# A change to a kernel

A Trainium2 kernel in Tile. Each change is traced through the code before it is run; then its result is given, and at the end why.

## The inputs

From the reference program:

~~~python
D_MODEL = 1024
BATCH = 1
SEQ = 256
DEPTH = 4
N_MIXERS = 3
HEAD_DIM = 64
PLE_DIM = 256
D_FF = 4 * D_MODEL
NORM_EPS = 1e-6
NEG_INF = -1e30
Q_BLOCK = 128
REL_BUCKETS = 32
REL_MAX_DIST = 128
REL_HEADS = D_MODEL // HEAD_DIM
DA_HEADS = D_MODEL // (2 * HEAD_DIM)
DA_IN = 3 * D_MODEL
NSA_HEADS = D_MODEL // HEAD_DIM
NSA_KV_GROUPS = 4
NSA_GROUP_SIZE = NSA_HEADS // NSA_KV_GROUPS
NSA_CMP_LEN = 32
NSA_CMP_STRIDE = 16
NSA_CMP_HIDDEN = 256
NSA_SEL_LEN = 64
NSA_TOP_N = 16
NSA_WINDOW = 512
NSA_Q_CHUNK = 64
NSA_FORCE_SCORE = 1e4
NSA_KV_DIM = NSA_KV_GROUPS * HEAD_DIM
NSA_IN = NSA_HEADS * HEAD_DIM + 6 * NSA_KV_DIM + 3 * NSA_HEADS
FOX_HEADS = D_MODEL // HEAD_DIM
FOX_IN = 3 * D_MODEL + FOX_HEADS
N_DA = (DEPTH + 2) // 3
N_NSA = (DEPTH + 1) // 3
N_FOX = DEPTH // 3
kernel_name = 'hybrid_diff_nsa_fox_trunk'
_drawn_inputs = setup_inputs
def setup_inputs(seed: int = 0) -> dict:
    key = jax.random.key(seed)
    ks = list(jax.random.split(key, 24))
    def nrm(i, shape, scale):
        return jax.random.normal(ks[i], shape, jnp.float32) * scale
    D = D_MODEL
    return {
        'x': nrm(0, (BATCH, SEQ, D), 1.0),
        'p': nrm(1, (DEPTH, BATCH, SEQ, PLE_DIM), 1.0),
        'rel_bias': nrm(2, (REL_BUCKETS, REL_HEADS), 0.5),
        'norm_g': 1.0 + nrm(3, (DEPTH, 4, D), 0.02),
        'mlp_w1': nrm(4, (DEPTH, D, D_FF), D ** -0.5),
        'mlp_w2': nrm(5, (DEPTH, D_FF, D), D_FF ** -0.5),
        'ple_w': nrm(6, (DEPTH, PLE_DIM, D), PLE_DIM ** -0.5),
        'ple_gate_w': nrm(7, (DEPTH, D, D), D ** -0.5),
        'da_w_in': nrm(8, (N_DA, D, DA_IN), D ** -0.5),
        'da_lambda': nrm(9, (N_DA, 4, HEAD_DIM), 0.1),
        'da_subln': 1.0 + nrm(10, (N_DA, 2 * HEAD_DIM), 0.02),
        'da_w_out': nrm(11, (N_DA, D, D), D ** -0.5),
        'nsa_w_in': nrm(12, (N_NSA, D, NSA_IN), D ** -0.5),
        'nsa_cmp_pe': nrm(13, (N_NSA, 2, NSA_CMP_LEN, HEAD_DIM), 0.1),
        'nsa_cmp_w1': nrm(14, (N_NSA, 2, NSA_CMP_LEN * HEAD_DIM, NSA_CMP_HIDDEN), (NSA_CMP_LEN * HEAD_DIM) ** -0.5),
        'nsa_cmp_w2': nrm(15, (N_NSA, 2, NSA_CMP_HIDDEN, HEAD_DIM), NSA_CMP_HIDDEN ** -0.5),
        'nsa_w_out': nrm(16, (N_NSA, D, D), D ** -0.5),
        'fox_w_in': nrm(17, (N_FOX, D, FOX_IN), D ** -0.5),
        'fox_b_f': 3.0 + nrm(18, (N_FOX, FOX_HEADS), 1.0),
        'fox_w_out': nrm(19, (N_FOX, D, D), D ** -0.5),
    }
def setup_inputs(seed=0):
    import zlib
    import numpy as np
    out = dict(_drawn_inputs(seed))
    spreads = {}
    factors = {}
    for name, (base, spread) in spreads.items():
        noise = np.random.default_rng([zlib.crc32(name.encode()), seed]).standard_normal(out[name].shape)
        drawn = base * np.exp(spread * noise) if base else spread * noise
        out[name] = __import__('jax').numpy.asarray(drawn.astype(out[name].dtype))
    for name, factor in factors.items():
        out[name] = (out[name] * factor).astype(out[name].dtype)
    return out
~~~

## The kernel

This version passes the check below. Parts that the changes do not touch are left out, as marked.

~~~python
import math
from contextlib import ExitStack
import numpy as np
import concourse.bass as bass
import concourse.tile as tile
from concourse import mybir
from concourse.masks import make_identity
from concourse._compat import with_exitstack
F32 = mybir.dt.float32
F32R = mybir.dt.float32r
BF16 = mybir.dt.bfloat16
AF = mybir.ActivationFunctionType
ALU = mybir.AluOpType
AX = mybir.AxisListType
P = 128
D = 1024
S = 256
DEPTH = 4
KD = D // P
HD = 64
NH = 16
FF = 4096
PLE = 256
EPS = 1e-6
BIG = 1.0e30
NCMP = 15
SKEW = 384
# ... lines 28 to 47 left out
class Trunk:
    def __init__(self, ctx, tc, a):
        self.tc, self.nc, self.a = tc, tc.nc, a
        self.sb = ctx.enter_context(tc.tile_pool(name="sb", bufs=1))
        self.ps = ctx.enter_context(tc.tile_pool(name="ps", bufs=1, space=bass.MemoryType.PSUM))
        self.dr = ctx.enter_context(tc.tile_pool(name="dr", bufs=1, space=bass.MemoryType.DRAM))
        self.n = 0
    def t(self, shape, tag, bufs=1, dt=F32):
        self.n += 1
        return self.sb.tile(shape, dt, tag=tag, bufs=bufs, name=f"{tag}_{self.n}")
    def acc(self):
        self.n += 1
        return self.ps.tile([P, 2, 512], F32, tag="acc", bufs=2, name=f"acc_{self.n}")
    def wk(self):
        self.n += 1
        return self.ps.tile([P, 512], F32, tag="wk", bufs=2, name=f"wk_{self.n}")
    def pj(self):
        self.n += 1
        return self.ps.tile([P, 512], F32, tag="pj", bufs=2, name=f"pj_{self.n}")
    def big(self, dt=F32R):
        return self.t([P, KD, S], "big", 4, dt)
    def s4(self, shape, dt=F32):
        return self.t(shape, "s4", 8, dt)
    def m2(self, shape, dt=F32):
        return self.t(shape, "m2", 5, dt)
    def small(self, shape):
        return self.t(shape, "small", 24)
    def mid(self, shape):
        return self.t(shape, "mid", 7)
    def raw(self, src, shape):
        w = self.t([P] + shape, "raw", 3)
        dst = w if len(shape) == 2 else w.rearrange("p (k g) r d -> p k (g r d)", g=2)
        self.nc.sync.dma_start(dst, src)
        return w
    def split(self, w, shape):
        wh = self.t([P] + shape, "wh", 4, F32R)
        wl = self.t([P] + shape, "wl", 4, F32R)
        self.nc.scalar.activation(wh, w, AF.Copy)
        self.nc.vector.tensor_tensor(wl, w, wh.bitcast(F32), op=ALU.subtract)
        return wh, wl
    def unit(self, src, shape):
        return self.split(self.raw(src, shape), shape)
    def three(self, out, lh, ll, rh, rl, first, last):
        mm = self.nc.tensor.matmul
        mm(out, lh, rh, start=first, stop=False)
        mm(out, lh, rl, start=False, stop=False)
        mm(out, ll, rh, start=False, stop=last)
    def rows(self, src, k0):
        return src[k0 * P : (k0 + 2) * P, :].rearrange("(c p) n -> p c n", p=P)
    def rms(self, src, n_over_cols=1.0 / 32.0):
        nc = self.nc
        junk = self.m2([P, D], BF16)
        ms = self.small([P, 1])
        nc.scalar.activation(junk, src, AF.Square, scale=n_over_cols, accum_out=ms)
        return self.rpow(ms, 1)
# ... lines 103 to 109 left out
    def g_row(self, i, k):
        g = self.t([P, D], "g", 2)
        self.nc.gpsimd.dma_start(g, self.a["norm_g"][i, k : k + 1, :].to_broadcast([P, D]))
        return g
    def transpose_split(self, src, hi, lo, t, scale=None, n=KD, c0=0):
        nc = self.nc
        for b in range(0, n, 4):
            m = min(4, n - b)
            pt = self.wk()
            for c in range(m):
                nc.tensor.transpose(pt[:, c * P : (c + 1) * P], src[:, (b + c) * P : (b + c + 1) * P], self.ident)
            pv = pt[:, : m * P].rearrange("p (c q) -> p c q", q=P)
            oh = hi[:, c0 + b : c0 + b + m, t * P : (t + 1) * P]
            ol = lo[:, c0 + b : c0 + b + m, t * P : (t + 1) * P]
            if scale is None:
                nc.scalar.activation(oh, pv, AF.Copy)
                nc.vector.tensor_tensor(ol, pv, oh.bitcast(F32), op=ALU.subtract)
            else:
                nc.scalar.activation(oh, pv, AF.Copy, scale=scale)
                nc.vector.scalar_tensor_tensor(ol, pv, scale, oh.bitcast(F32), op0=ALU.mult, op1=ALU.subtract)
    def prenorm(self, t, g, hT):
        x = self.x[t]
        r = self.rms(x)
        xn = self.s4([P, D])
        self.nc.vector.scalar_tensor_tensor(xn, x, r, g, op0=ALU.mult, op1=ALU.mult)
        self.transpose_split(xn, hT[0], hT[1], t)
    def postnorm(self, t, y, g):
        nc = self.nc
        x = self.x[t]
        yv = y.rearrange("p a b -> p (a b)")
        r = self.rms(yv)
        d = self.s4([P, D])
        nc.vector.scalar_tensor_tensor(d, yv, r, g, op0=ALU.mult, op1=ALU.mult)
        nc.vector.tensor_tensor(x, x, d, op=ALU.add)
    def lin_a(self, src, aT, done):
        units = [self.unit(self.rows(src, 2 * u), [2, D]) for u in range(4)]
        for t in range(2):
            y = self.acc()
            for u in range(4):
                self.mul_a(y, aT, t, 2 * u, units[u], u == 0, u == 3)
            done(t, y)
    def mul_a(self, y, aT, t, c0, w, first, last):
        ts = slice(t * P, (t + 1) * P)
        for k in range(2):
            for n in range(2):
                ns = slice(n * 512, (n + 1) * 512)
                self.three(
                    y[:, n, :], aT[0][:, c0 + k, ts], aT[1][:, c0 + k, ts],
                    w[0][:, k, ns], w[1][:, k, ns], first and k == 0, last and k == 1,
                )
    def lin_b(self, src, c0, hT):
        w = self.unit(src[:, c0 : c0 + 256].rearrange("(c p) n -> p c n", p=P), [KD, 256])
        o = self.pj()
        for b in range(2):
            for k in range(KD):
                bs = slice(b * P, (b + 1) * P)
                self.three(
                    o[:, b * S : (b + 1) * S], w[0][:, k, bs], w[1][:, k, bs],
                    hT[0][:, k, :], hT[1][:, k, :], k == 0, k == KD - 1,
                )
        return o
    def consts(self, layers):
        nc, a = self.nc, self.a
        self.ident = self.t([P, P], "ident")
        make_identity(nc, self.ident)
        self.nhalf = self.t([P, 16], "nhalf")
        nc.gpsimd.memset(self.nhalf, -0.5)
        cc = self.t([P, 2 * P + 1], "cc")
        nc.gpsimd.dma_start(cc, a["consts"])
        self.triu, self.tri_big, self.cmp_row = cc[:, 0:P], cc[:, P : 2 * P], cc[:, 2 * P : 2 * P + 1]
        self.ones = self.t([P, P], "ones")
        nc.gpsimd.memset(self.ones, 1.0)
        oh = self.t([33, 2, 512], "nb", 2)
        nc.gpsimd.dma_start(oh, a["buckets"])
        tab = self.t([33, NH], "tab")
        nc.gpsimd.memset(tab, BIG)
        nc.gpsimd.dma_start(tab[0:32, :], a["rel_bias"])
        pr = self.wk()
        nc.tensor.matmul(pr[:NH, :], tab, oh[:, 0, :], start=True, stop=True)
        rs = self.m2([NH, 512])
        nc.vector.tensor_copy(rs, pr[:NH, :])
        row = self.dr.tile([NH, 512], F32, tag="row", name="row")
        nc.gpsimd.dma_start(row, rs)
        self.skew = self.dr.tile([NH, P, SKEW], F32, tag="skew", name="skew")
        for h in range(NH):
            src = bass.AP(tensor=row.tensor, offset=row.offset + h * 512, ap=[[0, P], [1, SKEW]])
            nc.gpsimd.dma_start(self.skew[h], src)
        if 1 in layers:
            self.ncb = ncb = self.t([P, 2, NH, NCMP], "ncb")
            for t in range(2):
                pb = self.wk()
                for n in range(NCMP):
                    u0 = P * t - 16 * n - 31 + 256
                    nc.tensor.matmul(pb[:, n * NH : (n + 1) * NH], oh[:, 1, u0 : u0 + P], tab, start=True, stop=True)
                nc.vector.tensor_copy(ncb[:, t, :, :], pb[:, : NCMP * NH].rearrange("p (n h) -> p h n", h=NH))
    def bias_load(self, h0):
        nb = self.t([P, 4, S], "nb", 2)
        k = self.skew
        src = bass.AP(
            tensor=k.tensor, offset=k.offset + h0 * P * SKEW + 127,
            ap=[[SKEW - 1, P], [P * SKEW, 4], [1, S]],
        )
        self.nc.gpsimd.dma_start(nb, src)
        return nb
    def soft(self, e, sc, n, bias):
# ... lines 215 to 223 left out
        return s
    def evac(self, dst, o, scale=1.0):
        self.nc.scalar.activation(dst.rearrange("p a b -> p (a b)"), o, AF.Copy, scale=scale)
    def v_proj(self, src, hT):
        vs = []
        def done(t, y):
            v = self.s4([P, D])
            self.nc.scalar.activation(v, y.rearrange("p a b -> p (a b)"), AF.Copy)
            vs.append(v)
        self.lin_a(src, hT, done)
        return vs
    def diff(self, i, ia, hT):
        nc, a = self.nc, self.a
        w_in = a["da_w_in"][ia]
        lam_init = 0.8 - 0.6 * math.exp(-0.3 * i)
        lf = self.mid([P, 4, HD])
# ... lines 240 to 244 left out
        ll = self.mid([P, HD])
# ... lines 246 to 249 left out
        nc.scalar.activation(le, ld, AF.Exp)
        nlam = self.small([P, 1])
        nc.vector.scalar_tensor_tensor(nlam, le[:, 1:2], -lam_init, le[:, 0:1], op0=ALU.add, op1=ALU.subtract)
        vs = self.v_proj(w_in[:, 2 * D : 3 * D], hT)
        oT = (self.big(), self.big())
        def item(u, t, q, k, shared):
            if t == 0:
                shared["nb"] = self.bias_load(4 * u)
# ... lines 258 to 309 left out
    def pipeline(self, items):
        live = []
        for it in items:
            live.append(it)
            live = [g for g in live if next(g, self) is not self]
        while live:
            live = [g for g in live if next(g, self) is not self]
    def heads(self, w_in, hT, item):
        def items():
            qk = {}
            def project(u):
                qk[u] = self.s4([P, 2, 2, S])
                self.evac(qk[u][:, 0], self.lin_b(w_in, 256 * u, hT), -0.125)
                self.evac(qk[u][:, 1], self.lin_b(w_in, D + 256 * u, hT))
            project(0)
            for u in range(4):
                if u < 3:
                    project(u + 1)
                shared = {}
                for t in range(2):
                    yield item(u, t, qk[u][:, 0], qk[u][:, 1], shared)
        self.pipeline(items())
    def fox(self, i, hT):
        nc, a = self.nc, self.a
        w_in = a["fox_w_in"][0]
        wf = self.m2([P, KD, NH])
        nc.gpsimd.dma_start(wf, w_in[:, 3 * D :].rearrange("(c p) n -> p c n", p=P))
        bf = self.small([P, NH])
        nc.gpsimd.dma_start(bf, a["fox_b_f"][0].unsqueeze(0).to_broadcast([P, NH]))
        vs = self.v_proj(w_in[:, 2 * D : 3 * D], hT)
        pf = self.wk()
        lf = self.small([P, 2, NH])
        for t in range(2):
            ts = slice(t * P, (t + 1) * P)
# ... lines 344 to 354 left out
        nc.scalar.activation(ze, za, AF.Exp, scale=-1.0)
        zl = self.small([P, 2, NH])
        nc.scalar.activation(zl, ze, AF.Ln, bias=1.0)
        nc.vector.scalar_tensor_tensor(lf, z, 0.0, zl, op0=ALU.min, op1=ALU.subtract)
        pc = self.wk()
        nc.tensor.matmul(pc[:NH, 0:P], lf[:, 0, :], self.triu, start=True, stop=True)
        nc.tensor.matmul(pc[:NH, P:S], lf[:, 0, :], self.ones, start=True, stop=False)
        nc.tensor.matmul(pc[:NH, P:S], lf[:, 1, :], self.triu, start=False, stop=True)
        cs = self.mid([NH, S])
        nc.vector.tensor_copy(cs, pc[:NH, :S])
        crow = self.dr.tile([NH, S], F32, tag="crow", name="crow")
        nc.gpsimd.dma_start(crow, cs)
        oT = (self.big(), self.big())
        def item(u, t, q, k, shared):
            if t == 0:
                c1 = shared["c1"] = self.t([P, 4, S], "nb", 2)
                src = bass.AP(tensor=crow.tensor, offset=crow.offset + 4 * u * S, ap=[[0, P], [1, 4 * S]])
                nc.gpsimd.dma_start(c1.rearrange("p a b -> p (a b)"), src)
                tri = self.tri_big.unsqueeze(1).to_broadcast([P, 4, P])
                cb = self.m2([P, 4, P])
                nc.vector.tensor_tensor(cb, c1[:, :, 0:P], tri, op=ALU.add)
                nc.vector.tensor_tensor(c1[:, :, P:S], c1[:, :, P:S], tri, op=ALU.add)
            else:
# ... lines 378 to 406 left out
        return oT
    def split_out(self, o, oT, c0, n, t):
        oh, ol = [z[:, c0 : c0 + n, t * P : (t + 1) * P] for z in oT]
        self.nc.scalar.activation(oh, o, AF.Copy)
        self.nc.vector.tensor_tensor(ol, o, oh.bitcast(F32), op=ALU.subtract)
    def compress(self, kind, kT, kc):
# ... lines 413 to 415 left out
        pp = self.wk()
# ... lines 417 to 423 left out
        blk = self.s4([P, 16, 4, NCMP])
        for g in range(4):
            st = k2[:, g, 0:1]
            src = bass.AP(tensor=st.tensor, offset=st.offset, ap=[st.ap[0], [2, 16], [16, NCMP]])
            nc.vector.tensor_tensor(blk[:, :, g, :], src, peT.unsqueeze(2).to_broadcast([P, 16, NCMP]), op=ALU.add)
        ph = self.wk()
        w1 = a["nsa_cmp_w1"][0, kind].rearrange("(j p) c -> p j c", p=P)
        nb = 4 * NCMP
        ws = [self.raw(w1[:, 8 * u : 8 * u + 8, :], [8, 256]) for u in range(2)]
        for c in range(2):
            for j in range(16):
                nc.tensor.matmul(
                    ph[:, c * nb : (c + 1) * nb], ws[j // 8][:, j % 8, c * P : (c + 1) * P], blk[:, j, :, :].rearrange("p g n -> p (g n)"),
                    start=j == 0, stop=j == 15,
                )
        x = self.mid([P, 2 * nb])
        nc.vector.tensor_copy(x, ph[:, : 2 * nb])
        u = self.mid([P, 2 * nb])
        nc.vector.tensor_tensor(u, x, x, op=ALU.mult)
        nc.vector.tensor_scalar(u, u, 0.044715, 1.0, op0=ALU.mult, op1=ALU.add)
        nc.vector.tensor_tensor(u, u, x, op=ALU.mult)
        nc.scalar.activation(u, u, AF.Exp, scale=-2.0 * math.sqrt(2.0 / math.pi))
# ... lines 446 to 454 left out
        w2 = self.mid([P, 2, 2, HD])
# ... lines 456 to 471 left out
    def nsa(self, i, hT):
        nc, a = self.nc, self.a
        w_in = a["nsa_w_in"][0]
        C0 = NH * HD
        wg = self.m2([P, KD, 48])
        nc.gpsimd.dma_start(wg, w_in[:, C0 + 1536 : C0 + 1584].rearrange("(c p) n -> p c n", p=P))
        ncb = self.ncb
        va = self.s4([P, 2, 2, 256])
        vs = [va[:, 0], va[:, 1]]
        vw = [self.unit(w_in[:, C0 + c : C0 + c + 256].rearrange("(c p) n -> p c n", p=P), [KD, 256]) for c in (768, 1280)]
        pg = self.acc()[:, 0, :]
        for t in range(2):
            ts = slice(t * P, (t + 1) * P)
            pv = self.pj()
            for z in range(2):
                for k in range(KD):
                    self.three(pv[:, z * 256 : (z + 1) * 256], hT[0][:, k, ts], hT[1][:, k, ts], vw[z][0][:, k, :], vw[z][1][:, k, :], k == 0, k == KD - 1)
            nc.scalar.activation(vs[t].rearrange("p a b -> p (a b)"), pv, AF.Copy)
            for k in range(KD):
                for z in range(2):
                    nc.tensor.matmul(
                        pg[:, t * 48 : (t + 1) * 48], hT[z][:, k, ts].bitcast(F32), wg[:, k, :],
                        start=k == 0 and z == 0, stop=k == KD - 1 and z == 1,
                    )
        gate = self.t([P, 2, NH, 3], "gate")
        gv = gate.rearrange("p t h z -> p (t h z)")
        nc.scalar.activation(gv, pg[:, :96], AF.Exp, scale=-1.0)
        nc.vector.tensor_scalar(gv, gv, 1.0, None, op0=ALU.add)
        nc.vector.reciprocal(gv, gv)
        nc.vector.tensor_scalar(gate[:, 0, :, 0], gate[:, 0, :, 0], self.cmp_row, None, op0=ALU.mult)
        kcT = self.mid([P, P])
        vcd = self.mid([P, 4, HD])
        for kind, kc in ((0, kcT), (1, vcd)):
            kT = self.m2([P, 2, S])
            self.evac(kT, self.lin_b(w_in, C0 + 256 * kind, hT))
            self.compress(kind, kT, kc)
        ksw = self.s4([P, 2, 2, S])
        for z, c in ((0, 512), (1, 1024)):
            o = self.lin_b(w_in, C0 + c, hT)
            nc.scalar.activation(ksw[:, :, z, :], o.rearrange("p (a b) -> p a b", a=2), AF.Copy)
        oT = (self.big(), self.big())
        def q_pair(ap):
            src = w_in[:, 512 * ap : 512 * ap + 512].rearrange("(c p) n -> p c n", p=P)
            us = []
            for u in range(2):
                w = self.raw(src[:, 4 * u : 4 * u + 4, :], [8, 4, HD])
                us.append(self.split(w.rearrange("p k r d -> p r k d"), [4, 8, HD]))
            qt = self.s4([P, 4, S])
            for r2 in range(2):
                o = self.pj()
                for rr in range(2):
                    r = 2 * r2 + rr
                    for k in range(KD):
                        w = us[k // 4]
                        st = [z[:, r, 2 * (k % 4) : 2 * (k % 4) + 2, :].rearrange("p g d -> p (g d)") for z in w]
                        self.three(o[:, rr * S : (rr + 1) * S], st[0], st[1], hT[0][:, k, :], hT[1][:, k, :], k == 0, k == KD - 1)
                nc.scalar.activation(qt[:, 2 * r2 : 2 * r2 + 2, :].rearrange("p a b -> p (a b)"), o, AF.Copy, scale=-0.125)
            return qt
        def cmp_soft(ap, t, qt):
            qs = slice(t * P, (t + 1) * P)
            v = self.mid([P, 8, NCMP])
            for g2 in range(2):
                g = 2 * ap + g2
                hs = slice(g2 * HD, (g2 + 1) * HD)
                sc = self.wk()
                for r in range(4):
                    nc.tensor.matmul(sc[:, r * NCMP : (r + 1) * NCMP], qt[hs, r, qs], kcT[hs, 32 * g : 32 * g + NCMP], start=True, stop=True)
                nc.vector.tensor_tensor(
                    v[:, 4 * g2 : 4 * g2 + 4, :], sc[:, : 4 * NCMP].rearrange("p (h n) -> p h n", h=4), ncb[:, t, 4 * g : 4 * g + 4, :], op=ALU.add,
                )
            m = self.small([P, 8])
            nc.vector.tensor_reduce(m, v, axis=AX.X, op=ALU.min)
            nc.vector.tensor_tensor(v, v, m.unsqueeze(2).to_broadcast([P, 8, NCMP]), op=ALU.subtract)
            nc.scalar.activation(v, v, AF.Exp, scale=-1.0)
            s = self.small([P, 8])
            nc.vector.tensor_reduce(s, v, axis=AX.X, op=ALU.add)
            nc.vector.reciprocal(s, s)
            nc.vector.tensor_tensor(s, s, gate[:, t, 8 * ap : 8 * ap + 8, 0], op=ALU.mult)
            pc = self.mid([P, 4, 2, 32])
            nc.gpsimd.memset(pc, 0.0)
            for g2 in range(2):
                nc.vector.tensor_tensor(
                    pc[:, :, g2, 0:NCMP], v[:, 4 * g2 : 4 * g2 + 4, :], s[:, 4 * g2 : 4 * g2 + 4].unsqueeze(2).to_broadcast([P, 4, NCMP]), op=ALU.mult,
                )
            pt = self.wk()
            for r in range(4):
                nc.tensor.transpose(pt[0:HD, r * P : (r + 1) * P], pc[:, r, :, :].rearrange("p g n -> p (g n)"), self.ident)
            pcT = self.m2([P, 4, P])
            g0 = ap * HD
            nc.scalar.activation(pcT[g0 : g0 + HD].rearrange("p a b -> p (a b)"), pt[0:HD, :], AF.Copy)
            return pcT[g0 : g0 + HD]
        def item(ap, t, g2, rp, qt, nb, pcT):
            nk = t + 1
            w = nk * P
# ... lines 566 to 578 left out
            for rr in range(2):
# ... lines 580 to 596 left out
                nc.tensor.matmul(ov, vcd[rows, g, :], pcT[:, r, :], start=False, stop=True)
            self.split_out(po[:, :P].unsqueeze(1), oT, 2 * g + rp, 1, t)
        def items():
            qt = {0: q_pair(0)}
            for ap in range(2):
                if ap == 0:
                    qt[1] = q_pair(1)
                nbs = [self.bias_load(8 * ap + 4 * g2) for g2 in range(2)]
                for t in range(2):
                    pcT = cmp_soft(ap, t, qt[ap])
                    for g2 in range(2):
                        for rp in range(2):
                            yield item(ap, t, g2, rp, qt[ap], nbs[g2], pcT)
        self.pipeline(items())
        return oT
    def mlp(self, i, hT, done):
        nc, a = self.nc, self.a
        w1, w2 = a["mlp_w1"][i], a["mlp_w2"][i]
        NG = FF // 512
        ys = [None, None]
        def up(gi):
            h = (self.s4([P, 4, S], F32R), self.s4([P, 4, S], F32R))
            for b in range(2):
                o = self.lin_b(w1, 512 * gi + 256 * b, hT)
                z = self.m2([P, 512])
                nc.scalar.activation(z, o, AF.Relu)
                q = self.m2([P, 512])
                nc.vector.tensor_tensor(q, z, z, op=ALU.mult)
                hv = [v[:, 2 * b : 2 * b + 2, :].rearrange("p a b -> p (a b)") for v in h]
                nc.scalar.activation(hv[0], q, AF.Copy)
                nc.vector.tensor_tensor(hv[1], q, hv[0].bitcast(F32), op=ALU.subtract)
            return h
        def up_tok(gis):
            h, w = {}, {}
            for gi in gis:
                h[gi] = (self.s4([P, 4, S], F32R), self.s4([P, 4, S], F32R))
                w[gi] = [self.unit(w1[:, 512 * gi + 256 * b : 512 * gi + 256 * b + 256].rearrange("(c p) n -> p c n", p=P), [KD, 256]) for b in range(2)]
            for t in range(2):
                ts = slice(t * P, (t + 1) * P)
                for gi in gis:
                    o = self.pj()
                    for b in range(2):
                        for k in range(KD):
                            self.three(o[:, b * 256 : (b + 1) * 256], hT[0][:, k, ts], hT[1][:, k, ts], w[gi][b][0][:, k, :], w[gi][b][1][:, k, :], k == 0, k == KD - 1)
                    z = self.m2([P, 512])
                    nc.scalar.activation(z, o, AF.Relu)
                    nc.vector.tensor_tensor(z, z, z, op=ALU.mult)
                    self.transpose_split(z, h[gi][0], h[gi][1], t, n=4)
            return h
        def down(gs):
            for gi, h in gs:
                ws[gi] = [self.unit(self.rows(w2, 4 * gi + 2 * u), [2, D]) for u in range(2)]
            for t in range(2):
                if ys[t] is None:
                    ys[t] = self.acc()
                for gi, h in gs:
                    for u in range(2):
                        self.mul_a(ys[t], h, t, 2 * u, ws[gi][u], gi == 0 and u == 0, gi == NG - 1 and u == 1)
                if gs[-1][0] == NG - 1:
                    done(t, ys[t])
        ws = {}
        hs = up_tok((0, 1))
        for gi in range(2, NG):
            down([(gi - 2, hs.pop(gi - 2))])
            hs[gi] = up(gi)
        down([(NG - 2, hs.pop(NG - 2)), (NG - 1, hs.pop(NG - 1))])
    def ple_proj(self, i):
        nc, a = self.nc, self.a
        w = self.unit(self.rows(a["ple_w"][i], 0), [2, D])
        pT = (self.t([P, 2, S], "pT", 2, F32R), self.t([P, 2, S], "pT", 2, F32R))
        pps = []
        pin = self.t([P, 2, PLE], "pin", 1)
        nc.gpsimd.dma_start(pin, a["p"][i, 0].rearrange("(t p) n -> p t n", p=P))
        for t in range(2):
            self.transpose_split(pin[:, t, :], pT[0], pT[1], t, n=2)
        for t in range(2):
            pp = self.s4([P, D])
            for n in range(2):
                y = self.pj()
                ns = slice(n * 512, (n + 1) * 512)
                for k in range(2):
                    ts = slice(t * P, (t + 1) * P)
                    self.three(y, pT[0][:, k, ts], pT[1][:, k, ts], w[0][:, k, ns], w[1][:, k, ns], k == 0, k == 1)
                nc.scalar.activation(pp[:, ns], y, AF.Copy)
            pps.append(pp)
        return pps
    def ple_gate(self, i, xT, pps, done):
        nc = self.nc
        def fin(t, y):
            s = self.s4([P, D])
            nc.scalar.activation(s, y.rearrange("p a b -> p (a b)"), AF.Sigmoid)
            nc.vector.tensor_tensor(s, s, pps[t], op=ALU.mult)
            nc.vector.tensor_tensor(self.x[t], self.x[t], s, op=ALU.add)
            done(t)
        self.lin_a(self.a["ple_gate_w"][i], xT, fin)
    def run(self, layers):
        nc, a = self.nc, self.a
        self.x = []
        for t in range(2):
            x = self.t([P, D], f"x{t}")
            nc.sync.dma_start(x, a["x"][0, t * P : (t + 1) * P, :])
            self.x.append(x)
        self.consts(layers)
        hT = (self.big(), self.big())
# ... lines 701 to 703 left out
        for li, i in enumerate(layers):
            kind = i % 3
            if kind == 0:
                oT = self.diff(i, i // 3, hT)
# ... lines 708 to 715 left out
            hT = (self.big(), self.big())
            def mixed(t, y):
                self.postnorm(t, y, g1)
                self.prenorm(t, g2, hT)
            pps = self.ple_proj(i)
            self.lin_a(w_out, oT, mixed)
            g3 = self.g_row(i, 3)
            xT = (self.big(), self.big())
            def fed(t, y):
                self.postnorm(t, y, g3)
                self.transpose_split(self.x[t], xT[0], xT[1], t)
            self.mlp(i, hT, fed)
            last = li == len(layers) - 1
            if not last:
                hT = (self.big(), self.big())
                g0 = self.g_row(layers[li + 1], 0)
# ... lines 732 to 737 left out
@with_exitstack
def trunk_kernel(ctx: ExitStack, tc: tile.TileContext, a: dict, layers=range(DEPTH)):
    Trunk(ctx, tc, a).run(list(layers))
_INS = [
# ... lines 742 to 746 left out
def kernel(**inputs):
# ... lines 748 to 754 left out
    for name, v in given.items():
        arrays[f"in_{name}_dram"] = v
        a[name] = nc.dram_tensor(f"in_{name}_dram", v.shape, mybir.dt.from_np(v.dtype), kind="ExternalInput").ap()
    a["out"] = nc.dram_tensor("out_0_dram", (1, S, D), F32, kind="ExternalOutput").ap()
# ... lines 759 to 763 left out
~~~

## The check

Each version is built for the chip and then run in the instruction-level simulator with its race detector on. The run must end, and the outputs must be finite and agree with the reference within bounds. A version can fail by a data race, a semaphore race, a deadlock, NaN or inf, wrong values, a read of memory that it has not written, or a refusal by the build. The simulator fills memory that was never written with NaN and refuses most reads of bytes that still belong to an earlier tile. Tile gives a tile its slot at its first write; tiles of one tag take their slots in the order in which the code first writes them, while other ready work may be reordered; a deadlock over slots is found when the kernel is built. The race detector takes semaphore waits and drains, with what follows from them, as order. Queue order serves between TensorE's matmuls and transposes, except in the row-tile case below; on another engine it does not order a compute instruction's write after an earlier compute instruction's read, whatever the distance. It also counts as data races, when nothing orders them, two engines on one PSUM bank and 32-partition quadrant, reads included; two matmuls from different row tiles of one tiling mode into one bank and quadrant; and two Pool instructions in which different Q7 cores both read or both write the same 16 partitions, the cores being counted from each operand's start partition. A wait on an engine's compute instruction covers its earlier compute instructions. Most reads of SBUF or PSUM bytes last written under another tensor's name are refused, padding included.

## Change 1, to the kernel above

~~~diff
--- before.py
+++ after.py
@@ -24,6 +24,9 @@
 EPS = 1e-6
 BIG = 1.0e30
 NCMP = 15
+NRAW = 3
+NSPLIT = 11
+ORDER = [(0, 0), (0, 1), (1, 0), (1, 1), (2, 0), (2, 1), (3, 0), (3, 1)]
 SKEW = 384
 def rel_bucket(dist):
     n = np.maximum(dist, 0)
@@ -73,27 +76,31 @@
     def small(self, shape):
         return self.t(shape, "small", 24)
     def mid(self, shape):
-        return self.t(shape, "mid", 7)
+        return self.t(shape, "mid", 6)
     def raw(self, src, shape):
-        w = self.t([P] + shape, "raw", 3)
+        w = self.t([P] + shape, "raw", NRAW)
         dst = w if len(shape) == 2 else w.rearrange("p (k g) r d -> p k (g r d)", g=2)
         self.nc.sync.dma_start(dst, src)
         return w
     def split(self, w, shape):
-        wh = self.t([P] + shape, "wh", 4, F32R)
-        wl = self.t([P] + shape, "wl", 4, F32R)
+        wh = self.t([P] + shape, "wh", NSPLIT, F32R)
+        wl = self.t([P] + shape, "wl", NSPLIT, F32R)
         self.nc.scalar.activation(wh, w, AF.Copy)
         self.nc.vector.tensor_tensor(wl, w, wh.bitcast(F32), op=ALU.subtract)
         return wh, wl
-    def unit(self, src, shape):
-        return self.split(self.raw(src, shape), shape)
-    def three(self, out, lh, ll, rh, rl, first, last):
+    def unit(self, src, k0, nk, c0, nc):
+        v = src[k0 * P : (k0 + nk) * P, c0 : c0 + nc].rearrange("(c p) n -> p c n", p=P)
+        return self.split(self.raw(v, [nk, nc]), [nk, nc])
+    def panel(self, src, c0, nc, nk):
+        us = [self.unit(src, k, min(nk, KD - k), c0, nc) for k in range(0, KD, nk)]
+        return [tuple(z[:, k % nk, :] for z in us[k // nk]) for k in range(KD)]
+    def three(self, out, l, r, first, last):
         mm = self.nc.tensor.matmul
-        mm(out, lh, rh, start=first, stop=False)
-        mm(out, lh, rl, start=False, stop=False)
-        mm(out, ll, rh, start=False, stop=last)
-    def rows(self, src, k0):
-        return src[k0 * P : (k0 + 2) * P, :].rearrange("(c p) n -> p c n", p=P)
+        mm(out, l[0], r[0], start=first, stop=False)
+        mm(out, l[1], r[0], start=False, stop=False)
+        mm(out, l[0], r[1], start=False, stop=last)
+    def tok(self, aT, k, t):
+        return tuple(z[:, k, t * P : (t + 1) * P] for z in aT)
     def rms(self, src, n_over_cols=1.0 / 32.0):
         nc = self.nc
         junk = self.m2([P, D], BF16)
@@ -141,47 +148,36 @@
         d = self.s4([P, D])
         nc.vector.scalar_tensor_tensor(d, yv, r, g, op0=ALU.mult, op1=ALU.mult)
         nc.vector.tensor_tensor(x, x, d, op=ALU.add)
-    def lin_a(self, src, aT, done):
-        units = [self.unit(self.rows(src, 2 * u), [2, D]) for u in range(4)]
+    def lin_a(self, src, c0, aT, done):
+        w = self.panel(src, c0, D, 1)
         for t in range(2):
             y = self.acc()
-            for u in range(4):
-                self.mul_a(y, aT, t, 2 * u, units[u], u == 0, u == 3)
+            for k in range(KD):
+                self.mul_a(y, self.tok(aT, k, t), w[k], k == 0, k == KD - 1)
             done(t, y)
-    def mul_a(self, y, aT, t, c0, w, first, last):
-        ts = slice(t * P, (t + 1) * P)
-        for k in range(2):
-            for n in range(2):
-                ns = slice(n * 512, (n + 1) * 512)
-                self.three(
-                    y[:, n, :], aT[0][:, c0 + k, ts], aT[1][:, c0 + k, ts],
-                    w[0][:, k, ns], w[1][:, k, ns], first and k == 0, last and k == 1,
-                )
+    def mul_a(self, y, a, w, first, last):
+        for n in range(2):
+            ns = slice(n * 512, (n + 1) * 512)
+            self.three(y[:, n, :], a, (w[0][:, ns], w[1][:, ns]), first, last)
     def lin_b(self, src, c0, hT):
-        w = self.unit(src[:, c0 : c0 + 256].rearrange("(c p) n -> p c n", p=P), [KD, 256])
+        w = self.panel(src, c0, 256, 4)
         o = self.pj()
         for b in range(2):
+            bs = slice(b * P, (b + 1) * P)
             for k in range(KD):
-                bs = slice(b * P, (b + 1) * P)
                 self.three(
-                    o[:, b * S : (b + 1) * S], w[0][:, k, bs], w[1][:, k, bs],
-                    hT[0][:, k, :], hT[1][:, k, :], k == 0, k == KD - 1,
+                    o[:, b * S : (b + 1) * S], (w[k][0][:, bs], w[k][1][:, bs]), (hT[0][:, k, :], hT[1][:, k, :]), k == 0, k == KD - 1,
                 )
         return o
-    def consts(self, layers):
+    def consts(self):
         nc, a = self.nc, self.a
         self.ident = self.t([P, P], "ident")
         make_identity(nc, self.ident)
         self.nhalf = self.t([P, 16], "nhalf")
         nc.gpsimd.memset(self.nhalf, -0.5)
-        cc = self.t([P, 2 * P + 1], "cc")
-        nc.gpsimd.dma_start(cc, a["consts"])
-        self.triu, self.tri_big, self.cmp_row = cc[:, 0:P], cc[:, P : 2 * P], cc[:, 2 * P : 2 * P + 1]
-        self.ones = self.t([P, P], "ones")
-        nc.gpsimd.memset(self.ones, 1.0)
-        oh = self.t([33, 2, 512], "nb", 2)
-        nc.gpsimd.dma_start(oh, a["buckets"])
+        oh = self.onehot()
         tab = self.t([33, NH], "tab")
+        self.tab = tab
         nc.gpsimd.memset(tab, BIG)
         nc.gpsimd.dma_start(tab[0:32, :], a["rel_bias"])
         pr = self.wk()
@@ -194,14 +190,19 @@
         for h in range(NH):
             src = bass.AP(tensor=row.tensor, offset=row.offset + h * 512, ap=[[0, P], [1, SKEW]])
             nc.gpsimd.dma_start(self.skew[h], src)
-        if 1 in layers:
-            self.ncb = ncb = self.t([P, 2, NH, NCMP], "ncb")
-            for t in range(2):
-                pb = self.wk()
-                for n in range(NCMP):
-                    u0 = P * t - 16 * n - 31 + 256
-                    nc.tensor.matmul(pb[:, n * NH : (n + 1) * NH], oh[:, 1, u0 : u0 + P], tab, start=True, stop=True)
-                nc.vector.tensor_copy(ncb[:, t, :, :], pb[:, : NCMP * NH].rearrange("p (n h) -> p h n", h=NH))
+    def onehot(self):
+        oh = self.t([33, 2, 512], "nb", 2)
+        self.nc.gpsimd.dma_start(oh, self.a["buckets"])
+        return oh
+    def cmp_bias(self, ncb):
+        nc = self.nc
+        oh = self.onehot()
+        for t in range(2):
+            pb = self.wk()
+            for n in range(NCMP):
+                u0 = P * t - 16 * n - 31 + 256
+                nc.tensor.matmul(pb[:, n * NH : (n + 1) * NH], oh[:, 1, u0 : u0 + P], self.tab, start=True, stop=True)
+            nc.vector.tensor_copy(ncb[:, t, :, :], pb[:, : NCMP * NH].rearrange("p (n h) -> p h n", h=NH))
     def bias_load(self, h0):
         nb = self.t([P, 4, S], "nb", 2)
         k = self.skew
@@ -224,13 +225,13 @@
         return s
     def evac(self, dst, o, scale=1.0):
         self.nc.scalar.activation(dst.rearrange("p a b -> p (a b)"), o, AF.Copy, scale=scale)
-    def v_proj(self, src, hT):
+    def v_proj(self, src, c0, hT):
         vs = []
         def done(t, y):
             v = self.s4([P, D])
             self.nc.scalar.activation(v, y.rearrange("p a b -> p (a b)"), AF.Copy)
             vs.append(v)
-        self.lin_a(src, hT, done)
+        self.lin_a(src, c0, hT, done)
         return vs
     def diff(self, i, ia, hT):
         nc, a = self.nc, self.a
@@ -250,7 +251,7 @@
         nc.scalar.activation(le, ld, AF.Exp)
         nlam = self.small([P, 1])
         nc.vector.scalar_tensor_tensor(nlam, le[:, 1:2], -lam_init, le[:, 0:1], op0=ALU.add, op1=ALU.subtract)
-        vs = self.v_proj(w_in[:, 2 * D : 3 * D], hT)
+        vs = self.v_proj(w_in, 2 * D, hT)
         oT = (self.big(), self.big())
         def item(u, t, q, k, shared):
             if t == 0:
@@ -322,21 +323,25 @@
                 self.evac(qk[u][:, 0], self.lin_b(w_in, 256 * u, hT), -0.125)
                 self.evac(qk[u][:, 1], self.lin_b(w_in, D + 256 * u, hT))
             project(0)
-            for u in range(4):
-                if u < 3:
-                    project(u + 1)
-                shared = {}
-                for t in range(2):
-                    yield item(u, t, qk[u][:, 0], qk[u][:, 1], shared)
+            shared = {u: {} for u in range(4)}
+            for n, (u, t) in enumerate(ORDER):
+                yield item(u, t, qk[u][:, 0], qk[u][:, 1], shared[u])
+                if n in (0, 2, 4):
+                    project(n // 2 + 1)
         self.pipeline(items())
     def fox(self, i, hT):
         nc, a = self.nc, self.a
         w_in = a["fox_w_in"][0]
         wf = self.m2([P, KD, NH])
         nc.gpsimd.dma_start(wf, w_in[:, 3 * D :].rearrange("(c p) n -> p c n", p=P))
+        tris = self.mid([P, 2, P])
+        nc.gpsimd.dma_start(tris, a["consts"][:, 0 : 2 * P].rearrange("p (a b) -> p a b", a=2))
+        triu, tri_big = tris[:, 0, :], tris[:, 1, :]
+        ones = self.mid([P, P])
+        nc.gpsimd.memset(ones, 1.0)
         bf = self.small([P, NH])
         nc.gpsimd.dma_start(bf, a["fox_b_f"][0].unsqueeze(0).to_broadcast([P, NH]))
-        vs = self.v_proj(w_in[:, 2 * D : 3 * D], hT)
+        vs = self.v_proj(w_in, 2 * D, hT)
         pf = self.wk()
         lf = self.small([P, 2, NH])
         for t in range(2):
@@ -357,9 +362,9 @@
         nc.scalar.activation(zl, ze, AF.Ln, bias=1.0)
         nc.vector.scalar_tensor_tensor(lf, z, 0.0, zl, op0=ALU.min, op1=ALU.subtract)
         pc = self.wk()
-        nc.tensor.matmul(pc[:NH, 0:P], lf[:, 0, :], self.triu, start=True, stop=True)
-        nc.tensor.matmul(pc[:NH, P:S], lf[:, 0, :], self.ones, start=True, stop=False)
-        nc.tensor.matmul(pc[:NH, P:S], lf[:, 1, :], self.triu, start=False, stop=True)
+        nc.tensor.matmul(pc[:NH, 0:P], lf[:, 0, :], triu, start=True, stop=True)
+        nc.tensor.matmul(pc[:NH, P:S], lf[:, 0, :], ones, start=True, stop=False)
+        nc.tensor.matmul(pc[:NH, P:S], lf[:, 1, :], triu, start=False, stop=True)
         cs = self.mid([NH, S])
         nc.vector.tensor_copy(cs, pc[:NH, :S])
         crow = self.dr.tile([NH, S], F32, tag="crow", name="crow")
@@ -370,7 +375,7 @@
                 c1 = shared["c1"] = self.t([P, 4, S], "nb", 2)
                 src = bass.AP(tensor=crow.tensor, offset=crow.offset + 4 * u * S, ap=[[0, P], [1, 4 * S]])
                 nc.gpsimd.dma_start(c1.rearrange("p a b -> p (a b)"), src)
-                tri = self.tri_big.unsqueeze(1).to_broadcast([P, 4, P])
+                tri = tri_big.unsqueeze(1).to_broadcast([P, 4, P])
                 cb = self.m2([P, 4, P])
                 nc.vector.tensor_tensor(cb, c1[:, :, 0:P], tri, op=ALU.add)
                 nc.vector.tensor_tensor(c1[:, :, P:S], c1[:, :, P:S], tri, op=ALU.add)
@@ -429,11 +434,11 @@
         ph = self.wk()
         w1 = a["nsa_cmp_w1"][0, kind].rearrange("(j p) c -> p j c", p=P)
         nb = 4 * NCMP
-        ws = [self.raw(w1[:, 8 * u : 8 * u + 8, :], [8, 256]) for u in range(2)]
+        ws = [self.raw(w1[:, 4 * u : 4 * u + 4, :], [4, 256]) for u in range(4)]
         for c in range(2):
             for j in range(16):
                 nc.tensor.matmul(
-                    ph[:, c * nb : (c + 1) * nb], ws[j // 8][:, j % 8, c * P : (c + 1) * P], blk[:, j, :, :].rearrange("p g n -> p (g n)"),
+                    ph[:, c * nb : (c + 1) * nb], ws[j // 4][:, j % 4, c * P : (c + 1) * P], blk[:, j, :, :].rearrange("p g n -> p (g n)"),
                     start=j == 0, stop=j == 15,
                 )
         x = self.mid([P, 2 * nb])
@@ -473,38 +478,43 @@
         nc, a = self.nc, self.a
         w_in = a["nsa_w_in"][0]
         C0 = NH * HD
-        wg = self.m2([P, KD, 48])
-        nc.gpsimd.dma_start(wg, w_in[:, C0 + 1536 : C0 + 1584].rearrange("(c p) n -> p c n", p=P))
-        ncb = self.ncb
+        own = self.s4([P, D])
+        ncb = own[:, 0:480].rearrange("p (t h n) -> p t h n", t=2, h=NH)
+        kcT = own[:, 480:608]
+        vcd = own[:, 608:864].rearrange("p (g d) -> p g d", g=4)
+        gate = own[:, 864:960].rearrange("p (t h z) -> p t h z", t=2, h=NH)
+        gv = own[:, 864:960]
+        gp = gv.rearrange("p (t z) -> p t z", t=2)
+        row = self.small([P, 1])
+        nc.gpsimd.dma_start(row, a["consts"][:, 2 * P : 2 * P + 1])
+        self.cmp_bias(ncb)
         va = self.s4([P, 2, 2, 256])
         vs = [va[:, 0], va[:, 1]]
-        vw = [self.unit(w_in[:, C0 + c : C0 + c + 256].rearrange("(c p) n -> p c n", p=P), [KD, 256]) for c in (768, 1280)]
-        pg = self.acc()[:, 0, :]
-        for t in range(2):
-            ts = slice(t * P, (t + 1) * P)
-            pv = self.pj()
-            for z in range(2):
-                for k in range(KD):
-                    self.three(pv[:, z * 256 : (z + 1) * 256], hT[0][:, k, ts], hT[1][:, k, ts], vw[z][0][:, k, :], vw[z][1][:, k, :], k == 0, k == KD - 1)
-            nc.scalar.activation(vs[t].rearrange("p a b -> p (a b)"), pv, AF.Copy)
+        w_vs = self.panel(w_in, C0 + 768, 256, 4)
+        w_vw = self.panel(w_in, C0 + 1280, 304, 3)
+        w_kv = self.panel(w_in, C0, 512, 2)
+        kvT = self.s4([P, 4, S])
+        for t in range(2):
+            y = self.acc()
             for k in range(KD):
-                for z in range(2):
-                    nc.tensor.matmul(
-                        pg[:, t * 48 : (t + 1) * 48], hT[z][:, k, ts].bitcast(F32), wg[:, k, :],
-                        start=k == 0 and z == 0, stop=k == KD - 1 and z == 1,
-                    )
-        gate = self.t([P, 2, NH, 3], "gate")
-        gv = gate.rearrange("p t h z -> p (t h z)")
-        nc.scalar.activation(gv, pg[:, :96], AF.Exp, scale=-1.0)
+                self.three(y[:, 0, :256], self.tok(hT, k, t), w_vs[k], k == 0, k == KD - 1)
+            for k in range(KD):
+                self.three(y[:, 1, :304], self.tok(hT, k, t), w_vw[k], k == 0, k == KD - 1)
+            nc.scalar.activation(vs[t], y[:, :, :256], AF.Copy)
+            nc.vector.tensor_copy(gp[:, t, :], y[:, 1, 256:304])
+            o = self.pj()
+            for k in range(KD):
+                self.three(o, self.tok(hT, k, t), w_kv[k], k == 0, k == KD - 1)
+            kv = self.m2([P, 512])
+            nc.scalar.activation(kv, o, AF.Copy)
+            pt = self.wk()
+            for c in range(4):
+                nc.tensor.transpose(pt[:, c * P : (c + 1) * P], kv[:, c * P : (c + 1) * P], self.ident)
+            nc.scalar.activation(kvT[:, :, t * P : (t + 1) * P], pt.rearrange("p (c q) -> p c q", q=P), AF.Copy)
+        nc.scalar.activation(gv, gv, AF.Exp, scale=-1.0)
         nc.vector.tensor_scalar(gv, gv, 1.0, None, op0=ALU.add)
         nc.vector.reciprocal(gv, gv)
-        nc.vector.tensor_scalar(gate[:, 0, :, 0], gate[:, 0, :, 0], self.cmp_row, None, op0=ALU.mult)
-        kcT = self.mid([P, P])
-        vcd = self.mid([P, 4, HD])
-        for kind, kc in ((0, kcT), (1, vcd)):
-            kT = self.m2([P, 2, S])
-            self.evac(kT, self.lin_b(w_in, C0 + 256 * kind, hT))
-            self.compress(kind, kT, kc)
+        nc.vector.tensor_scalar(gate[:, 0, :, 0], gate[:, 0, :, 0], row, None, op0=ALU.mult)
         ksw = self.s4([P, 2, 2, S])
         for z, c in ((0, 512), (1, 1024)):
             o = self.lin_b(w_in, C0 + c, hT)
@@ -513,20 +523,22 @@
         def q_pair(ap):
             src = w_in[:, 512 * ap : 512 * ap + 512].rearrange("(c p) n -> p c n", p=P)
             us = []
-            for u in range(2):
-                w = self.raw(src[:, 4 * u : 4 * u + 4, :], [8, 4, HD])
-                us.append(self.split(w.rearrange("p k r d -> p r k d"), [4, 8, HD]))
+            for k in range(0, KD, 2):
+                w = self.raw(src[:, k : k + 2, :], [4, 4, HD])
+                us.append(self.split(w.rearrange("p k r d -> p r k d"), [4, 4, HD]))
             qt = self.s4([P, 4, S])
             for r2 in range(2):
                 o = self.pj()
                 for rr in range(2):
                     r = 2 * r2 + rr
                     for k in range(KD):
-                        w = us[k // 4]
-                        st = [z[:, r, 2 * (k % 4) : 2 * (k % 4) + 2, :].rearrange("p g d -> p (g d)") for z in w]
-                        self.three(o[:, rr * S : (rr + 1) * S], st[0], st[1], hT[0][:, k, :], hT[1][:, k, :], k == 0, k == KD - 1)
+                        st = [z[:, r, 2 * (k % 2) : 2 * (k % 2) + 2, :].rearrange("p g d -> p (g d)") for z in us[k // 2]]
+                        self.three(o[:, rr * S : (rr + 1) * S], st, (hT[0][:, k, :], hT[1][:, k, :]), k == 0, k == KD - 1)
                 nc.scalar.activation(qt[:, 2 * r2 : 2 * r2 + 2, :].rearrange("p a b -> p (a b)"), o, AF.Copy, scale=-0.125)
             return qt
+        q0 = q_pair(0)
+        for kind, kc in ((0, kcT), (1, vcd)):
+            self.compress(kind, kvT[:, 2 * kind : 2 * kind + 2, :], kc)
         def cmp_soft(ap, t, qt):
             qs = slice(t * P, (t + 1) * P)
             v = self.mid([P, 8, NCMP])
@@ -597,16 +609,18 @@
                 nc.tensor.matmul(ov, vcd[rows, g, :], pcT[:, r, :], start=False, stop=True)
             self.split_out(po[:, :P].unsqueeze(1), oT, 2 * g + rp, 1, t)
         def items():
-            qt = {0: q_pair(0)}
+            qt = {0: q0}
+            n = 0
             for ap in range(2):
-                if ap == 0:
-                    qt[1] = q_pair(1)
                 nbs = [self.bias_load(8 * ap + 4 * g2) for g2 in range(2)]
                 for t in range(2):
                     pcT = cmp_soft(ap, t, qt[ap])
                     for g2 in range(2):
                         for rp in range(2):
                             yield item(ap, t, g2, rp, qt[ap], nbs[g2], pcT)
+                            n += 1
+                            if n == 1:
+                                qt[1] = q_pair(1)
         self.pipeline(items())
         return oT
     def mlp(self, i, hT, done):
@@ -630,14 +644,13 @@
             h, w = {}, {}
             for gi in gis:
                 h[gi] = (self.s4([P, 4, S], F32R), self.s4([P, 4, S], F32R))
-                w[gi] = [self.unit(w1[:, 512 * gi + 256 * b : 512 * gi + 256 * b + 256].rearrange("(c p) n -> p c n", p=P), [KD, 256]) for b in range(2)]
+                w[gi] = [self.panel(w1, 512 * gi + 256 * b, 256, 4) for b in range(2)]
             for t in range(2):
-                ts = slice(t * P, (t + 1) * P)
                 for gi in gis:
                     o = self.pj()
                     for b in range(2):
                         for k in range(KD):
-                            self.three(o[:, b * 256 : (b + 1) * 256], hT[0][:, k, ts], hT[1][:, k, ts], w[gi][b][0][:, k, :], w[gi][b][1][:, k, :], k == 0, k == KD - 1)
+                            self.three(o[:, b * 256 : (b + 1) * 256], self.tok(hT, k, t), w[gi][b][k], k == 0, k == KD - 1)
                     z = self.m2([P, 512])
                     nc.scalar.activation(z, o, AF.Relu)
                     nc.vector.tensor_tensor(z, z, z, op=ALU.mult)
@@ -645,13 +658,13 @@
             return h
         def down(gs):
             for gi, h in gs:
-                ws[gi] = [self.unit(self.rows(w2, 4 * gi + 2 * u), [2, D]) for u in range(2)]
+                ws[gi] = [self.unit(w2, 4 * gi + k, 1, 0, D) for k in range(4)]
             for t in range(2):
                 if ys[t] is None:
                     ys[t] = self.acc()
                 for gi, h in gs:
-                    for u in range(2):
-                        self.mul_a(ys[t], h, t, 2 * u, ws[gi][u], gi == 0 and u == 0, gi == NG - 1 and u == 1)
+                    for k in range(4):
+                        self.mul_a(ys[t], self.tok(h, k, t), [z[:, 0, :] for z in ws[gi][k]], gi == 0 and k == 0, gi == NG - 1 and k == 3)
                 if gs[-1][0] == NG - 1:
                     done(t, ys[t])
         ws = {}
@@ -662,23 +675,25 @@
         down([(NG - 2, hs.pop(NG - 2)), (NG - 1, hs.pop(NG - 1))])
     def ple_proj(self, i):
         nc, a = self.nc, self.a
-        w = self.unit(self.rows(a["ple_w"][i], 0), [2, D])
-        pT = (self.t([P, 2, S], "pT", 2, F32R), self.t([P, 2, S], "pT", 2, F32R))
-        pps = []
-        pin = self.t([P, 2, PLE], "pin", 1)
+        w = [self.unit(a["ple_w"][i], k, 1, 0, D) for k in range(2)]
+        pT = (self.s4([P, 2, S], F32R), self.s4([P, 2, S], F32R))
+        pin = self.m2([P, 2, PLE])
         nc.gpsimd.dma_start(pin, a["p"][i, 0].rearrange("(t p) n -> p t n", p=P))
+        pd = self.dr.tile([2, P, D], F32, tag=f"pp{i}", name=f"pp{i}")
         for t in range(2):
             self.transpose_split(pin[:, t, :], pT[0], pT[1], t, n=2)
         for t in range(2):
+            y = self.acc()
+            for k in range(2):
+                self.mul_a(y, self.tok(pT, k, t), [z[:, 0, :] for z in w[k]], k == 0, k == 1)
             pp = self.s4([P, D])
-            for n in range(2):
-                y = self.pj()
-                ns = slice(n * 512, (n + 1) * 512)
-                for k in range(2):
-                    ts = slice(t * P, (t + 1) * P)
-                    self.three(y, pT[0][:, k, ts], pT[1][:, k, ts], w[0][:, k, ns], w[1][:, k, ns], k == 0, k == 1)
-                nc.scalar.activation(pp[:, ns], y, AF.Copy)
-            pps.append(pp)
+            nc.scalar.activation(pp, y.rearrange("p a b -> p (a b)"), AF.Copy)
+            nc.gpsimd.dma_start(pd[t], pp)
+        return pd
+    def ple_load(self, pd):
+        pps = [self.s4([P, D]) for _ in range(2)]
+        for t in range(2):
+            self.nc.gpsimd.dma_start(pps[t], pd[t])
         return pps
     def ple_gate(self, i, xT, pps, done):
         nc = self.nc
@@ -688,7 +703,7 @@
             nc.vector.tensor_tensor(s, s, pps[t], op=ALU.mult)
             nc.vector.tensor_tensor(self.x[t], self.x[t], s, op=ALU.add)
             done(t)
-        self.lin_a(self.a["ple_gate_w"][i], xT, fin)
+        self.lin_a(self.a["ple_gate_w"][i], 0, xT, fin)
     def run(self, layers):
         nc, a = self.nc, self.a
         self.x = []
@@ -696,11 +711,12 @@
             x = self.t([P, D], f"x{t}")
             nc.sync.dma_start(x, a["x"][0, t * P : (t + 1) * P, :])
             self.x.append(x)
-        self.consts(layers)
+        self.consts()
         hT = (self.big(), self.big())
         g = self.g_row(layers[0], 0)
         for t in range(2):
             self.prenorm(t, g, hT)
+        pds = {i: self.ple_proj(i) for i in layers}
         for li, i in enumerate(layers):
             kind = i % 3
             if kind == 0:
@@ -717,14 +733,14 @@
             def mixed(t, y):
                 self.postnorm(t, y, g1)
                 self.prenorm(t, g2, hT)
-            pps = self.ple_proj(i)
-            self.lin_a(w_out, oT, mixed)
+            self.lin_a(w_out, 0, oT, mixed)
             g3 = self.g_row(i, 3)
             xT = (self.big(), self.big())
             def fed(t, y):
                 self.postnorm(t, y, g3)
                 self.transpose_split(self.x[t], xT[0], xT[1], t)
             self.mlp(i, hT, fed)
+            pps = self.ple_load(pds[i])
             last = li == len(layers) - 1
             if not last:
                 hT = (self.big(), self.big())
~~~

### Trace

1. Hunks in order.
 - Constants: `NRAW = 3`, `NSPLIT = 11`, `ORDER`.
 - Tags: `mid` 7 to 6, `raw` keeps 3 slots, `wh`/`wl` 4 to 11.
 - `unit`/`panel`/`three`/`tok`: 4 KiB weight units; `three` swaps its second and third products.
 - `lin_a`, `mul_a`, `lin_b`: use panels.
 - `consts`: drops `cc`, `ones`, `ncb`; adds `onehot`, `cmp_bias` (tag `nb`).
 - `heads`: order of items and projections.
 - `fox`: `tris` and `ones` become `mid` tiles.
 - `compress`: `ws` becomes four `raw` tiles instead of two.
 - `nsa`: `own` (`s4`) holds ncb, kcT, vcd and gate; joint projections; `q_pair` with four units.
 - `mlp`: single-chunk units in `down`.
 - `ple_proj`: moved before the layers, results through DRAM; `ple_load`.

2. Space, in bytes per partition, from the printed tags. raw 3*4096 = 12288; wh and wl 22*4096 = 90112; big 4*8192 = 32768; s4 32768; m2 5*2048 = 10240; mid 6*1024 = 6144; g, nb and x0/x1 8192 each = 24576; small 24*128 = 3072; ident 512; nhalf 64; tab 64. The sum is 212608. The Trainium skill's SBUF page gives 224 KiB less 16 KiB of scratch, about 208 KiB. That leaves about 200 bytes. Left-out lines could hold a further tag or a larger small tile, so the margin is thin, but the printed tags fit.

3. Unit shapes. `panel(w_in, C0 + 1280, 304, 3)` has k = 0, 3, 6 with sizes 3, 3, 2; the largest is 3*304*4 = 3648 bytes, within 4096. Lookup `us[k // 3]` with `k % 3`: k = 7 gives unit 2, row 1, which exists. `panel(..., 512, 2)`, `(…, 256, 4)` and `(…, D, 1)` are each exactly 4096. The parameter named `nc` in `unit` and `panel` is only a width there; the engines are reached through `self`.

4. Are 11 wh slots enough? `lin_a` holds 8. `nsa` holds 2 + 3 + 4 = 9 across both `t`. `up_tok` holds 2*2*2 = 8. The last `down` holds 8. `q_pair` holds 4. All stay within 11.

5. PSUM groups. In `nsa`, y[:, 0] and y[:, 1] are separate banks, each with one group closed before the next use. `lin_b` still finishes b = 0 before b = 1 starts in the same bank. The reordering inside `three` keeps `start` on the first and `stop` on the last matmul. These accumulate correctly.

6. Raw tiles elsewhere: `split` reads w on ScalarE and VectorE right after its load, so each slot is freed without waiting for any later raw tile. Three slots serve those users.

7. Raw in `compress`: `ws = [self.raw(w1[:, 4 * u : 4 * u + 4, :], [4, 256]) for u in range(4)]`. The tiles are not split; the matmuls read them directly: `ws[j // 4][:, j % 4, c * P : (c + 1) * P]`. Are four tiles alive at once against `NRAW = 3`?
 - c = 0: j = 0..3 reads ws[0], 4..7 reads ws[1], 8..11 reads ws[2], 12..15 reads ws[3].
 - c = 1: j = 0..3 reads ws[0] again, and so on.
 So ws[0] is released only after c = 1, j = 3; ws[1] after c = 1, j = 7; ws[2] after c = 1, j = 11. ws[3] is first written by its DMA, fourth in tag order, when all three slots belong to ws[0..2]. It needs one of them released.

8. Could TensorE run c = 1, j = 0..3 before c = 0, j = 12? Both write `ph`, one `wk` tile and one bank, columns 0..59 and 60..119; two TensorE instructions on a bank keep queue order. Then c = 1, j = 0 stands behind c = 0, j = 12, which waits for the DMA of ws[3], which waits for the release of ws[0], which waits for c = 1, j = 3. This is a closed cycle. Had the matmuls been reordered instead, `start=j == 0` at c = 1 would clear the bank's written bits, as the Trainium skill's PSUM page states for `first_mm`, and c = 0's j = 12 would overwrite its partial sum. No order yields a right result. The old `ws` had two tiles in three slots, each of 8 chunks, so this did not arise. The left-out part of `compress` ends before `blk` and resumes after the GELU start; the `ws` lines themselves are all printed.

9. `nsa`, the rest. `own` is written by `cmp_bias` (480 columns), the gate copies (864..959) and presumably compress (480..863, partly unseen). The s4 tiles own, va, kvT, ksw, q0, k2 and blk number seven, under eight. `gp[:, t, :]` receives 48 columns from `y[:, 1, 256:304]`, the gate weights at 1280 + 256 = 1536, matching the old `wg`.

10. `ple`: each layer's `pd` has its own DRAM tag, is written from `pp`, then read in `ple_load` after `mlp`; Tile tracks that dependence. `pT` and `pin` are written before they are read.

11. `fox` and `diff`: mid at 6 slots with `tris` held throughout the items cannot be fully counted, because lines are left out. `heads`: `project(n // 2 + 1)` at n = 0, 2, 4 makes qk[1..3] before items 2, 4, 6, so no key is missing.

12. Weighing. The four-tile `ws` in three `raw` slots cannot be met on any order, and the build finds it while scheduling layer 1. The space margin of about 200 bytes is a lesser risk of a refusal. The forecast is a slot deadlock at the build.

Verdict before the run: it deadlocks (chance of passing: 3 in 100).

### Result

The version deadlocked.

~~~text
DeadlockException: Deadlock detected!
Tile g_1132_5585 (needed by I-5586, InstDMACopy from kernel.py::119) is waiting for a slot of tag 'g' of pool 'sb' (bufs=2); all of that tag's slots are held by g_1078_5367, g_1079_5369.
Tile nb_949_4870 (needed by I-4871, InstDMACopy from kernel.py::213) is waiting for a slot of tag 'nb' of pool 'sb' (bufs=2); all of that tag's slots are held by nb_819_4322, nb_820_4324.
Tile raw_798_4188 (needed by I-4189, InstDMACopy from kernel.py::83) is waiting for a slot of tag 'raw' of pool 'sb' (bufs=3); all of that tag's slots are held by raw_795_4182, raw_796_4184, raw_797_4186.
Tile acc_870_4573 (needed by I-4575, InstMatmult from kernel.py::587) is waiting for a slot of tag 'acc' of pool 'ps' (bufs=2); all of that tag's slots are held by acc_829_4358, acc_857_4528.
If the tiles on a line above must be live at the same time, raise bufs= for their tag or give some of them another tag.
  line 775, in kernel: with tile.TileContext(nc) as tc:
~~~

## Trying a fix

Steps 7 and 8 found it: `raw_798_4188` is a fourth `ws` tile, while `raw_795_4182`, `raw_796_4184` and `raw_797_4186` hold the three slots. The `g`, `nb` and `acc` waits follow. Four simultaneous slots are needed; tag `wh` has eleven, so no space is added.

~~~diff
--- before.py
+++ after.py
@@ -435,5 +435,7 @@
         w1 = a["nsa_cmp_w1"][0, kind].rearrange("(j p) c -> p j c", p=P)
         nb = 4 * NCMP
-        ws = [self.raw(w1[:, 4 * u : 4 * u + 4, :], [4, 256]) for u in range(4)]
+        ws = [self.t([P, 4, 256], "wh", NSPLIT) for _ in range(4)]
+        for z in range(4):
+            nc.sync.dma_start(ws[z], w1[:, 4 * z : 4 * z + 4, :])
         for c in range(2):
             for j in range(16):
~~~

All four tiles of one `compress` call can be live together in the eleven `wh` slots, and both calls together use eight. Earlier split users release their slots through earlier matmuls, so no cycle returns. Tile size stays 4096 bytes and the space total does not change. The remaining risk lies in the left-out lines: five long-lived `s4` tiles in `nsa`, and six `mid` slots with `tris` held in `fox`, could hide a second deadlock. Chance of passing: 77 in 100.

The patched version passed the check.

The run confirms that `ws` in tag `wh` passes the build and the simulator; the patched version was not run on a chip. The patch cures the fault for the check, and tile sizes and slot counts stay as the change set them. It gives up the use of `raw` for these loads, which now share slots with the split weights. That the `g`, `nb` and `acc` waits follow is an inference, since the message ranks none.

## Why change 1 failed

A tile keeps its slot until its last reader is done, so a loop that returns to each of its tiles in a second pass, kept in order behind the first as here by the one bank of `ph`, needs a slot for each tile. The message states that a tag's tiles share its `bufs` slots; the loop order is read from the code. Before the change, `compress` had two `ws` tiles of 8 chunks each for three `raw` slots, so both passes over them fitted.

On a chip. The build stops while the instructions are being ordered, so no program exists and nothing reaches a chip.

The trace in hindsight. Steps 7 and 8 decided it, and both hold for the loops as written: four tiles alive against three slots, and the TensorE order that closes the cycle. The message confirms the slot side; the TensorE order is not in it. The patched version leaves the loops, the flags and the bank alone and gives the tiles enough slots, and it passes.

Steps 8 and 12 speak of the loops as written. With j outside c each tile would be finished before the next is read, and the groups could be kept apart in two banks.

The sum in step 2 recounts to 212608 bytes, and the patched version keeps the same printed tags and sizes and passed. Step 9's "presumably compress" and the uncounted `mid` use in step 11 rested on left-out lines; the patched version leaves both as they were, and no second deadlock showed.

To carry over. When a change cuts one operand into more tiles of a tag, count the tiles that the consuming loop revisits against `bufs`: an outer loop that returns to each of its tiles, with its passes kept in order as here by the one bank of `ph`, keeps every tile alive until its last pass.
